# A change to a kernel

A Trainium2 kernel in Tile. Each change is traced through the code before it is run; then its result is given, and at the end why.

## The inputs

From the reference program:

~~~python
D_MODEL = 1024
BATCH = 1
SEQ = 2048
DEPTH = 1
DEC_BATCH = 8
DEC_SEQ = 8
PAST_LEN = 4096
PAGE_SIZE = 128
D_MIX = D_MODEL
HD_A = 64
H_A = (D_MIX // 2) // HD_A
D_A = H_A * HD_A
H_B = 4
DV_B = (D_MIX - D_A) // H_B
DK_B = DV_B // 2
D_B = H_B * DV_B
GATE_RANK = 16
GATE_TAU = 16.0
GLA_CHUNK = 64
DILATED = ((128, 1), (512, 4), (2048, 16))
MAX_WINDOW = 2048
BAND_BLOCK = 128
ROPE_THETA = 10000.0
EPS = 1e-6
SPLIT_SIZES = (D_A, D_A, D_A, H_B * DK_B, H_B * DK_B, D_B, GATE_RANK, D_A, D_B)
D_IN = sum(SPLIT_SIZES)
kernel_name = 'hymba_dilated_swa_gla_step'
_drawn_inputs = setup_inputs
def setup_inputs(seed: int = 0) -> dict:
    key = jax.random.key(seed)
    ks = jax.random.split(key, 13)
    win = min(MAX_WINDOW, PAST_LEN)
    nrm = lambda kk, shape, scale: scale * jax.random.normal(kk, shape, dtype=jnp.float32)
    return {
        'x_prompt': nrm(ks[0], (BATCH, SEQ, D_MODEL), 1.0),
        'x_sample': nrm(ks[1], (DEC_BATCH, DEC_SEQ, D_MODEL), 1.0),
        'cache_k_win': nrm(ks[2], (DEPTH, DEC_BATCH, win, H_A, HD_A), 1.0),
        'cache_v_win': nrm(ks[3], (DEPTH, DEC_BATCH, win, H_A, HD_A), 1.0),
        'state_gla': nrm(ks[4], (DEPTH, DEC_BATCH, H_B, DK_B, DV_B), 1.0),
        'norm_w': 1.0 + nrm(ks[5], (DEPTH, D_MODEL), 0.02),
        'w_in': nrm(ks[6], (DEPTH, D_MODEL, D_IN), D_MODEL ** -0.5),
        'w_gate_up': nrm(ks[7], (DEPTH, GATE_RANK, H_B * DK_B), GATE_RANK ** -0.5),
        'b_gate': nrm(ks[8], (DEPTH, H_B * DK_B), 0.1),
        'q_norm_w': 1.0 + nrm(ks[9], (DEPTH, HD_A), 0.02),
        'k_norm_w': 1.0 + nrm(ks[10], (DEPTH, HD_A), 0.02),
        'gla_norm_w': 1.0 + nrm(ks[11], (DEPTH, DV_B), 0.02),
        'w_out': nrm(ks[12], (DEPTH, D_MIX, D_MODEL), D_MIX ** -0.5),
    }
def setup_inputs(seed=0):
    import zlib
    import numpy as np
    out = dict(_drawn_inputs(seed))
    spreads = {}
    factors = {'q_norm_w': 62.511, 'gla_norm_w': 18.548}
    for name, (base, spread) in spreads.items():
        noise = np.random.default_rng([zlib.crc32(name.encode()), seed]).standard_normal(out[name].shape)
        drawn = base * np.exp(spread * noise) if base else spread * noise
        out[name] = __import__('jax').numpy.asarray(drawn.astype(out[name].dtype))
    for name, factor in factors.items():
        out[name] = (out[name] * factor).astype(out[name].dtype)
    return out
~~~

## The kernel

This version passes the check below. Parts that the changes do not touch are left out, as marked.

~~~python
from contextlib import ExitStack
import concourse.bass as bass
import concourse.tile as tile
from concourse import mybir
from concourse._compat import with_exitstack
F32 = mybir.dt.float32
F32R = mybir.dt.float32r
F16 = mybir.dt.float16
BF16 = mybir.dt.bfloat16
I32 = mybir.dt.int32
AF = mybir.ActivationFunctionType
ALU = mybir.AluOpType
AX = mybir.AxisListType
PSUM = bass.MemoryType.PSUM
DRAM = bass.MemoryType.DRAM
P = 128
D = 1024
KT = D // P
NH = 8
HD = 64
S = 2048
NT = S // P
NS = 64
EPS = 1e-6
BIG = 3.0e38
LEVELS = [1, 2, 4, 8, 16, 32, 64]
# ... lines 27 to 33 left out
BLOCKS = {
# ... lines 35 to 43 left out
def tile_hymba(ctx: ExitStack, tc: tile.TileContext, A: dict):
    nc = tc.nc
    PE, ACT, DVE, POOL, SP = nc.tensor, nc.scalar, nc.vector, nc.gpsimd, nc.sync
# ... lines 47 to 50 left out
    RT = S + NS
# ... lines 52 to 56 left out
    vb_d = scratch("vb_d", RT, 512)
    gb_d = scratch("gb_d", RT, 512)
    ga_d = scratch("ga_d", RT, 512)
    ob_d = scratch("ob_d", RT, 512)
# ... lines 61 to 67 left out
    qp_d = dram.tile([S, 2 * NH * HD], F16, name="qp_d")
    vp_d = dram.tile([S, 2 * NH * HD], F16, name="vp_d")
    x_p = A["x_prompt"].rearrange("b s d -> (b s) d")
    x_s = A["x_sample"].rearrange("b s d -> (b s) d")
    w_in = A["w_in"][0]
    w_out = A["w_out"][0]
    y_p = A["y_prompt"].rearrange("b s d -> (b s) d")
    y_s = A["y_sample"].rearrange("b s d -> (b s) d")
    kw_p = A["k_win_prompt"].rearrange("l b s h d -> (l b s) (h d)")
    vw_p = A["v_win_prompt"].rearrange("l b s h d -> (l b s) (h d)")
    kn_s = A["k_new_sample"].rearrange("l b s h d -> (l b s) (h d)")
    vn_s = A["v_new_sample"].rearrange("l b s h d -> (l b s) (h d)")
    cp = ctx.enter_context(tc.tile_pool(name="const", bufs=1))
    def const(name, shape, src, dt=F32, eng=None):
        t = cp.tile(shape, dt, name=name)
        (eng or SP).dma_start(t[:], src)
        return t
    ident = const("ident", [P, P], A["c_ident"])
    nw = const("nw", [P, KT], A["norm_w"][0].rearrange("(k p) -> p k", p=P))
    ident64 = cp.tile([P, 64], F32, name="ident64")
    for r0 in (0, 64):
        DVE.tensor_scalar(
            ident64[r0 : r0 + 64], ident[r0 : r0 + 64, r0 : r0 + 64], 0.125, None, ALU.mult
# ... lines 91 to 95 left out
    def rsqrt(pool, out, ss, scale, n, w, tag, factor=1.0, eng=None):
# ... lines 97 to 99 left out
        (eng or DVE).tensor_scalar(v[:n], ss, scale, EPS, ALU.mult, ALU.add)
# ... lines 101 to 103 left out
        half = -0.5 / factor**2
        if w == 1:
            DVE.tensor_scalar(a[:n], r[:n], r[:n], half, ALU.mult, ALU.mult)
            DVE.tensor_scalar(a[:n], a[:n], v[:n], 1.5, ALU.mult, ALU.add)
            DVE.tensor_scalar(out, a[:n], r[:n], None, ALU.mult)
            return
        if eng is not None:
            eng.tensor_tensor(a[:n], r[:n], r[:n], ALU.mult)
            eng.tensor_tensor(a[:n], a[:n], v[:n], ALU.mult)
            eng.tensor_scalar(a[:n], a[:n], half, 1.5, ALU.mult, ALU.add)
            eng.tensor_tensor(out, a[:n], r[:n], ALU.mult)
            return
        DVE.tensor_tensor(a[:n], r[:n], r[:n], ALU.mult)
# ... lines 117 to 123 stand in the diff
        def load(self):
            gl = self.pools[0]
# ... lines 126 to 131 stand in the diff
            gl, gt, ps_t, ps_s, ps_p = self.pools
            n, C, nch, tagp, zqk, zg = self.n, self.C, self.nch, self.tagp, self.zqk, self.zg
            prod = gt.tile([P, nch, 256], F32, name=f"prod_{tagp}", tag="gt", bufs=2)
            POOL.tensor_tensor(prod[:C], zqk[:C, :, 0:256], zqk[:C, :, 256:512], ALU.mult)
            dd = gt.tile([P, nch * 4], F32, name=f"dd_{tagp}", tag="dd")
# ... lines 137 to 152 stand in the diff
                PE.transpose(pg[:16, c * C : (c + 1) * C], zg[:C, c, :], ident[:C, :C])
            ACT.activation(gT[:16, :], pg[:16, :n], AF.Copy)
            for c in range(nch):
                pt = ps_p.tile([P, 512], F32, name=f"ptg_{tagp}_{c}", tag="PT")
                for i in range(4):
                    PE.transpose(
                        pt[:, i * C : (i + 1) * C], zqk[:C, c, i * P : (i + 1) * P], ident[:C, :C]
                    )
                pv = pt[:, : 4 * C].rearrange("p (a c) -> p a c", a=4)
                ACT.activation(
                    qT[:, :, c * C : (c + 1) * C], pv[:, 0:2, :], AF.Copy, scale=0.125
                )
                ACT.activation(kT[:, :, c * C : (c + 1) * C], pv[:, 2:4, :], AF.Copy)
            self.gT = gT
        def decay(self):
            gl, gt, ps_t, ps_s, ps_p = self.pools
            n, tagp, gT = self.n, self.tagp, self.gT
            u = ps_p.tile([P, 512], F32, name=f"u_{tagp}", tag="PT")
            for p in range(2):
                PE.matmul(
                    u[:, p * n : (p + 1) * n], self.st["wgu"][:, p * P : (p + 1) * P], gT[:, :],
                    start=True, stop=True,
                )
            la = gt.tile([P, 2, n], F32, name=f"la_{tagp}", tag="gt", bufs=2)
            laf = la[:].rearrange("p a c -> p (a c)")
            ACT.activation(laf, u[:, : 2 * n], AF.Abs)
# ... lines 179 to 190 stand in the diff
            halves = lambda f: f.rearrange("p (m two B) -> p m two B", two=2, B=B)
            M = n // B
            bv = halves(self.b[:].rearrange("p a c -> p (a c)"))
            D = gt.tile([P, 2 * n], F32, name=f"D_{self.tagp}_{B}", tag="D", bufs=2)
            dv = halves(D[:])
            POOL.tensor_tensor(
                dv, bv, bv[:, :, 0:1, B - 1 : B].to_broadcast([P, M, 2, B]), ALU.subtract
            )
            E = st["E"][li % 2]
            ev = E[:, :, :n].rearrange("p i (m B) -> p i m B", B=B)
            for i, (rows, half) in enumerate(
                ((slice(0, P), 0), (slice(0, 64), 1), (slice(64, P), 1))
            ):
                ACT.activation(
                    ev[rows, i], dv[rows, :, half, :], AF.Exp, scale=(2 * half - 1) / 16.0
                )
            ks, qbd = st["ks"][li % 3], st["qbd"][li % 3]
            kv, qv = (halves(f.rearrange("p a c -> p (a c)")) for f in (self.kT, self.qT))
            DVE.tensor_tensor(
                halves(ks[:, : 2 * n])[:, :, 0, :], kv[:, :, 0, :], ev[:, 0], ALU.mult
            )
            DVE.tensor_tensor(
                qbd[:, :, :n].rearrange("p i (m B) -> p i m B", B=B),
                qv[:, :, 1, :].unsqueeze(1).to_broadcast([P, 2, M, B]), ev[:, 1:3], ALU.mult,
            )
        def back(self, li):
            st, n, C, nch, B = self.st, self.n, self.C, self.nch, self.levels[li]
            ps_s, Ac = self.pools[3], self.Ac
            ks, qbd = st["ks"][li % 3], st["qbd"][li % 3]
            sc = ps_s.tile([P, 512], F32, name=f"sc_{self.tagp}_{B}", tag="S")
            if B == 64:
                for c in range(nch):
                    for p in range(2):
                        PE.matmul(
                            sc[:64, (c * 2 + p) * P : (c * 2 + p + 1) * P],
                            ks[:, p * n + c * C : p * n + c * C + 64],
                            qbd[:, :, (p * nch + c) * 64 : (p * nch + c + 1) * 64],
                            start=True, stop=True,
                        )
                ACT.activation(
                    self.full[0:64, :, 64:], sc[:64].rearrange("p (g t) -> p g t", t=64), AF.Copy
                )
                return
            for c in range(nch):
                for p in range(2):
                    o = (c * 2 + p) * 64
                    for k0 in range(0, C, 64):
                        PE.matmul(
                            sc[k0 : k0 + 64, o : o + 64],
                            ks[:, p * n + c * C + k0 : p * n + c * C + k0 + 64],
                            qbd[:, :, p * (n // 2) + (c * C + k0) // 2 :][:, :, :32],
                            start=True, stop=True,
                        )
            DVE.copy_predicated(
                Ac[:C].rearrange("p g (m two B) -> p g m two B", two=2, B=B)[:, :, :, 1, :],
                self.mask[:C, li].bitcast(I32).unsqueeze(1)
                .to_broadcast([C, nch * 4, 32]).rearrange("p g (m B) -> p g m B", B=B),
# ... lines 248 to 254 stand in the diff
        def filled(self):
            for k0 in (0, 64):
                ACT.activation(
                    self.full[k0 : k0 + 64, :, k0 : k0 + 64], self.Ac[k0 : k0 + 64], AF.Copy
                )
        def decayed(self, seg):
            gt, n, tagp = self.pools[1], self.n, self.tagp
            m = 2 * n // seg
            kd = self.kd = gt.tile([P, 2, n], F32, name=f"kd_{tagp}", tag="gt", bufs=2)
            bv = self.b[:].rearrange("p a c -> p (a c)").rearrange("p (m s) -> p m s", s=seg)
            POOL.tensor_tensor(
                kd[:].rearrange("p a c -> p (a c)").rearrange("p (m s) -> p m s", s=seg),
                bv[:, :, seg - 1 : seg].to_broadcast([P, m, seg]), bv, ALU.subtract,
            )
# ... lines 269 to 275 stand in the diff
                    o = (c * 2 + p) * P
                    PE.transpose(pt[:C, o : o + P], kd[:, p, c * C : (c + 1) * C], ident[:])
            kdt = self.kdt = gt.tile([P, nch, 256], F32, name=f"kdt_{self.tagp}", tag="kdt", bufs=1)
            DVE.tensor_copy(kdt[:C].rearrange("p c f -> p (c f)"), pt[:C, : nch * 256])
    def gla_out(gt, O, n, row0, tagp, ss):
        ob = gt.tile([P, 512], F32, name=f"ob_{tagp}", tag="ob", bufs=2)
        ACT.activation(ob[:n], O[:n], AF.Copy)
        SP.dma_start(ob_d[row0 : row0 + n, :], ob[:n])
        for h in range(4):
            jk = gt.tile([P, P], BF16, name=f"obq_{tagp}_{h}", tag="obq", bufs=2)
            ACT.activation(
                jk[:n], ob[:n, h * P : (h + 1) * P], AF.Square, accum_out=ss[:n, h : h + 1]
            )
    cnt = [0]
    def evac(out, in_):
        cnt[0] += 1
        if cnt[0] % 2:
            ACT.activation(out, in_, AF.Copy)
# ... lines 294 to 297 left out
    def chain(*gens):
        for g in gens:
            yield from g
    WAIT = object()
    def weave(*parts, until=()):
        until = list(until or parts)
        parts = list(parts)
        for p in parts:
            p.append(0)
        while any(any(q is p for p in parts) for q in until):
            for p in sorted(parts, key=lambda p: (p[2] + 0.5) / p[1]):
                r = next(p[0], parts)
                if r is not WAIT:
                    break
            p[2] += 1
            if r is parts:
                parts = [q for q in parts if q is not p]
        return [[g, n - done] for g, n, done in parts]
    ck, cv = (A[n_][0].rearrange("b w h d -> b w (h d)") for n_ in ("cache_k_win", "cache_v_win"))
    W = S
    with ExitStack() as c1:
        ps_Y, ps_S, ps_P, ps_O = (
            c1.enter_context(tc.tile_pool(name=f"ps_{n}", bufs=2, space=PSUM)) for n in "YSPO"
        )
        kp = c1.enter_context(tc.tile_pool(name="p1c", bufs=1))
        sm = c1.enter_context(tc.tile_pool(name="sm", bufs=2))
        wp = c1.enter_context(tc.tile_pool(name="wp", bufs=3))
        c_in, c_dot, c_first, c_att, c_b3 = (ExitStack() for _ in range(5))
        def right(stack, name, bufs):
            return stack.enter_context(
                tc.tile_pool(name=name, bufs=bufs, side="right", reuse_waits="tile")
            )
        wr = right(c_in, "wr", 4)
        zp = right(c_in, "zp", 2)
# ... lines 332 to 339 left out
        ap_ = c_att.enter_context(tc.tile_pool(name="ap", bufs=2))
        vp = c_att.enter_context(tc.tile_pool(name="vp", bufs=11))
        def const1(name, shape, src, dt=F32):
# ... lines 343 to 358 left out
        def attend(tag, nh, nb, scores, mask, vf, nmf, denf, OT, pre=None, post=None, neg=-1.0):
# ... lines 360 to 362 left out
                s_ps = ps_S.tile([P, 512], F32, name=f"s_{tag}", tag="S")
# ... lines 364 to 415 left out
        def fetch(t):
            n = NS if t == "s" else P
            if t in (0, 1, 2, 3):
                if t % 2 == 0:
                    early.append(ap_.tile([P, 2, D], F32, name=f"x_{t}", tag="qq"))
# ... lines 421 to 429 left out
        def prep(t):
# ... lines 431 to 443 left out
            jk = zp.tile([P, D], BF16, name=f"jk_{u}", tag="z1")
# ... lines 445 to 463 left out
            for half in range(2):
# ... lines 465 to 471 left out
                h = hi[:, 4 * half : 4 * half + 4, :]
                ACT.activation(h, ptv, AF.Copy)
                DVE.tensor_tensor(
                    lo[:, 4 * half : 4 * half + 4, :], ptv, h, ALU.subtract
# ... lines 476 to 485 left out
        def spread_max(v, tag):
# ... lines 487 to 490 left out
            PE.matmul(
                pt[:, P : P + 1], ident[:1, :1].to_broadcast([1, P]), m[:], start=True, stop=True
# ... lines 493 to 495 left out
        def load_w(name, between=(), behind=()):
            if name in ("o0", "o1"):
                src, c0, n, rows, sh = w_out, 512 * int(name[1]), 512, nwo, 1.0
            else:
                src, (c0, n), rows, sh = w_in, BLOCKS[name], nw, H_SCALE
            raws = []
            mx = sm.tile([P, KT], F32, name=f"wm_{name}", tag="wm")
            for k in range(KT):
                if k % 2 == 0:
                    pair = wr.tile([P, 2, 528], F32, name=f"wr_{name}_{k}", tag="wr")
                raw = pair[:, k % 2]
                SP.dma_start(raw[:, :n], src[k * P : (k + 1) * P, c0 : c0 + n])
                raws.append(raw)
                if k == KT // 2 - 1:
                    for f in between:
                        fetch(f)
            for f in behind:
                fetch(f)
            exact = name == "v"
            for k in range(KT):
                if exact:
                    DVE.tensor_reduce(
# ... lines 518 to 524 stand in the diff
                    )
                yield
            if exact:
                DVE.tensor_tensor(mx[:], mx[:], nwa[:], ALU.mult)
            m1 = sm.tile([P, 1], F32, name=f"w1_{name}", tag="w1")
            DVE.tensor_reduce(m1[:], mx[:], AX.X, ALU.max)
            pw = kp.tile([P, 1], F32, name=f"pw_{name}")
            DVE.tensor_scalar(
                pw[:], spread_max(m1[:], name), 2.0**-80 if exact else 2.0**-120, None, ALU.max
            )
            if not exact:
# ... lines 536 to 546 left out
            for k in range(KT):
                h, l = w[:, 0, k, :n], w[:, 1, k, :n]
                ACT.activation(h, raws[k][:, :n], AF.Copy, scale=nws[:, k : k + 1])
# ... lines 550 to 555 left out
        def at_once(gen):
            for _ in gen:
                pass
        gmax = {n_: kp.tile([P, NT + 1], F32, name=f"gmax_{n_}") for n_ in "ab"}
        heads = {}
        def qk_take(nm_, i, g, z, inv, n, t, row0):
            if i == 0:
                zs = xp.tile([P, 2, 512], F32, name=f"zs_{nm_}_{t}", tag="zs", bufs=1)
                ss = sm.tile([P, 2 * NH], F32, name=f"qs_{nm_}_{t}", tag="qs")
                cs = sm.tile([P, 2, 64], F32, name=f"cs_{nm_}_{t}", tag="cs")
                SP.dma_start(cs[:n], A["c_rope"][row0 : row0 + n])
                heads[t] = zs, ss, cs
            zs, ss, cs = heads[t]
            sq = zp.tile([P, 512], F32, name=f"sq_{nm_}_{t}", tag="z1")
            ACT.activation(sq[:n], z, AF.Square, scale=inv[:n])
            ACT.activation(zs[:n, i], z, AF.Copy, scale=inv[:n])
# ... lines 572 to 576 left out
        def qk_post(names, n, t):
# ... lines 578 to 589 left out
            t2 = zp.tile([P, 2, 512], F32, name=f"t2_{tag}", tag="z4", bufs=1)
            z4 = zs[:n, :g].rearrange("p g (h two d) -> p g h two d", two=2, d=32)
# ... lines 592 to 611 left out
        def post(name, z, inv, n, t):
            done.add((name, t))
            row0 = S if t == "s" else t * P
            rows = slice(row0, row0 + n)
            if name == "qkb":
                o = zp.tile([P, 512], F32, name=f"zq_{t}", tag="z1")
# ... lines 618 to 620 left out
                o = zp.tile([P, 512], F32, name=f"zg0_{t}", tag="z1")
# ... lines 622 to 625 left out
                o = zp.tile([P, 512], F32, name=f"zg1_{t}", tag="z1")
# ... lines 627 to 636 left out
            elif name == "v":
# ... lines 638 to 645 left out
                src = z.rearrange("p (h d) -> p h d", h=NH)
# ... lines 647 to 654 left out
        def qk_store(nm_, o, n, t, rows):
# ... lines 656 to 663 left out
            src = o.rearrange("p (h d) -> p h d", h=NH)
# ... lines 665 to 681 left out
            a = zp.tile([P, 2, 512], F32, name=f"za_{cnt[0]}", tag="z4", bufs=1)[:NS, 0]
# ... lines 683 to 694 left out
        def queries(m, pp):
            q = qs_[m, pp] = ap_.tile([P, 2, 4, 512], F16, name=f"qq_{m}_{pp}", tag="qq")
            for a in range(4):
                r0 = 512 * m + P * a
# ... lines 699 to 701 left out
        def unit(m, pp, br, x):
# ... lines 703 to 712 left out
            T = {}
# ... lines 714 to 735 left out
            def OT(i):
                if "O" not in T:
                    T["O"] = ps_O.tile([P, 512], F32, name=f"O_{br}_{m}_{pp}_{x}", tag="O")
# ... lines 739 to 773 left out
        def branch3(r):
            T = T3[r]
# ... lines 776 to 788 left out
            def OT(a, i):
                if ("O", a) not in T:
                    T["O", a] = ps_O.tile([P, 512], F32, name=f"O3_{r}_{a}", tag="O")
# ... lines 792 to 854 left out
        for n_ in gmax:
# ... lines 856 to 877 left out
        for nm_, src in (("q", A["q_norm_w"]), ("k", A["k_norm_w"])):
# ... lines 879 to 892 left out
        for n_, c_ in (("q", Q_SCALE), ("k", K_SCALE)):
# ... lines 894 to 929 left out
        def project(name, tiles):
            w, inv = loaded[name]
            _, ncol = BLOCKS[name]
# ... lines 933 to 962 left out
        def first(m):
# ... lines 964 to 977 left out
            for t in tiles:
                for name in "vqk":
                    if (name, t) == ("q", 15):
                        at_once(load_w("qkb"))
                    yield from project(name, [t])
# ... lines 983 to 987 left out
            if m == 1:
                for name in "qk":
                    yield from project(name, ["s"])
        for m in range(4):
            for _ in first(m):
                credit += 3 * rate
                while credit >= 1:
# ... lines 995 to 1004 left out
        c_first.close()
        order = {"qkb": [12, 13, 14, 15, *range(12)]}
        order.update((n_, list(range(NT))) for n_ in ("g", "gb"))
        uses = [(n_, t) for n_ in order for t in order[n_]]
        ahead.update((u, uses[i + 3][1]) for i, u in enumerate(uses[:-3]) if i)
# ... lines 1010 to 1012 left out
        def attention():
            while pump():
                yield
        def rest(*names):
            for t in ["s"] + order[names[0]]:
                for name in names:
                    yield from project(name, [t])
        def dots():
            while side:
                side.popleft()()
                yield
        att = [attention(), 5.2 * len(work)]
        host = [rest("qkb"), steps("qkb")]
        weave(host, att, [chain(load_w("g"), load_w("vb")), 4 * KT], [dots(), len(side) + 3])
        c_b3.close()
# ... lines 1028 to 1059 stand in the diff
        mixed = set()
        ob_ss = kp.tile([P, 4 * (NT + 1)], F32, name="ob_ss")
        POOL.memset(ob_ss[:], 1.0)
        def at_heads(t):
            c = 0 if t == "s" else 4 * (t + 1)
            return ob_ss[:, c : c + 4]
        def chunk(core, gc):
            c, r0 = gc % 2, gc * P
            ebv = core.eb[:].rearrange("p a (c s) -> p a c s", s=P)
            vb = vbs.pop(gc)
            old, new = Sbd[gc % 2], Sbd[(gc + 1) % 2]
            U = ps_O.tile([P, 512], F32, name=f"U_{gc}", tag="O")
            for h in range(4):
                p, j = divmod(h, 2)
                PE.matmul(
                    U[64 * j : 64 * j + 64, p * P : (p + 1) * P],
                    core.kdt[:, c, 64 * h : 64 * h + 64], vb[:, h * P : (h + 1) * P],
                    start=True, stop=True,
                )
            O = ps_O.tile([P, 512], F32, name=f"O_{gc}", tag="O")
            for p in range(2):
                if gc:
                    PE.matmul(
                        O[:, p * 256 : (p + 1) * 256], core.qe[:, p, c * P : (c + 1) * P],
                        old[:, p, :], start=True, stop=False,
                    )
                for j in range(2):
                    h = 2 * p + j
                    PE.matmul(
                        O[:, h * P : (h + 1) * P], full[:, c * 4 + h, :],
                        vb[:, h * P : (h + 1) * P], start=(gc == 0), stop=(gc == 0 or j == 1),
                    )
            for p in range(2):
                for j in range(2):
                    sl = slice(64 * j, 64 * j + 64)
                    DVE.scalar_tensor_tensor(
                        new[sl, p, j * P : (j + 1) * P], old[sl, p, j * P : (j + 1) * P],
                        ebv[sl, p, c, P - 1 : P],
                        U[sl, p * P : (p + 1) * P], ALU.mult, ALU.add,
                    )
            gla_out(gt, O, P, r0, f"c{gc}", at_heads(gc))
            mixed.add(gc)
        vbs = {}
        def fetch_vb(gc):
            vb = vbs[gc] = gl.tile([P, 512], F32, name=f"vb_{gc}", tag="vb")
            SP.dma_start(vb[:], vb_d[gc * P : (gc + 1) * P, :])
        def upto(name, t):
            while (name, t) not in done:
                yield WAIT
        def gla_prompt():
            NE, NL = S // 256, len(LEVELS)
            cores = [
# ... lines 1112 to 1119 stand in the diff
            cores[0].decay()
            yield
            for e in range(NE + 1):
                core = cores[e] if e < NE else None
                last = cores[e - 1] if e else None
                nxt = cores[e + 1] if e + 1 < NE else None
                for s in range(NL + 2):
                    if core and s < NL:
                        core.front(s)
                    if last and s == 0:
                        last.turned()
                        for c in range(2):
                            yield from upto("vb", 2 * e - 2 + c)
                            fetch_vb(2 * e - 2 + c)
                    if core and s >= 2:
                        core.back(s - 2)
                    if last and s in (1, 2):
                        chunk(last, 2 * e - 3 + s)
                    if not core:
                        if s == 2:
                            return
                        yield
                        continue
# ... lines 1143 to 1148 stand in the diff
                        nxt.decay()
                    if s == 7:
                        core.queries()
                        core.decayed(P)
                    if s == 8:
# ... lines 1154 to 1159 stand in the diff
            SP.dma_start(scn[:], A["c_scan_s"])
# ... lines 1161 to 1169 stand in the diff
            yield
            for li in range(3):
                core.front(li)
                yield
# ... lines 1174 to 1196 stand in the diff
                    SP.dma_start(
# ... lines 1198 to 1273 stand in the diff
            SP.dma_start(
                A["state_gla_prompt"][0, 0, h], fin[64 * j : 64 * j + 64, p, j * P : (j + 1) * P]
            )
        c_gla.close()
        cb = c1.enter_context(tc.tile_pool(name="cb", bufs=2, reuse_waits="tile"))
        cb1 = c1.enter_context(tc.tile_pool(name="cb1", bufs=1, reuse_waits="tile"))
        place = lambda t: slice(0, 1) if t == "s" else slice(t + 1, t + 2)
        p2, smx, smxa = (cb1.tile([P, NT + 1], F32, name=n_) for n_ in ("p2", "smx", "smxa"))
        va = cb1.tile([P, 2], F32, name="va")
        for i, c_ in enumerate((2048.0 / M_SCALE, 1.0 / (P_SCALE * W_SCALE * H_SCALE * V_SCALE))):
            DVE.tensor_scalar(va[:, i : i + 1], powers["v"][:], c_, None, ALU.mult)
        ob_rs = cb1.tile([P, 4 * (NT + 1)], F32, name="ob_rs")
        rsqrt(cb1, ob_rs[:], ob_ss[:], 1.0 / 128.0, P, 4 * (NT + 1), "ob")
# ... lines 1287 to 1294 left out
        def gates(t, n, rows):
            pool, tag = (cb1, "zs") if t == "s" else (cb, "z")
            z = pool.tile([P, 2, 512], F32, name=f"zl_{t}", tag=tag)
            for i, src in enumerate((ga_d, gb_d)):
                SP.dma_start(z[:n, i], src[rows, :])
# ... lines 1300 to 1304 left out
            for i, n_ in enumerate("ab"):
                DVE.tensor_tensor_reduce(
                    z[:n, i], z[:n, i], a[:n, i], 1.0, 0.28, ALU.mult, ALU.max,
                    gmax[n_][:n, place(t)],
# ... lines 1309 to 1311 left out
        def normed(t, n, rows):
            pool, tag = (cb1, "obs") if t == "s" else (cb, "ob")
            ob = pool.tile([P, 512], F32, name=f"obl_{t}", tag=tag)
            SP.dma_start(ob[:n], ob_d[rows, :])
            c = 0 if t == "s" else 4 * (t + 1)
            for h in range(4):
                s = slice(h * P, (h + 1) * P)
                ACT.activation(ob[:n, s], ob[:n, s], AF.Copy, scale=ob_rs[:n, c + h : c + h + 1])
            return ob
# ... lines 1321 to 1327 left out
        def turned(tag, mt):
            mhl = cb.tile([P, 2, KT, P], F16, name=f"mh_{tag}", tag="mh")
            for a in range(2):
                pt = ps_S.tile([P, KT, P], F16, name=f"tm_{tag}_{a}", tag="S")
                for k in range(KT):
                    PE.transpose(pt[:, k, :], mt[:, a, k * P : (k + 1) * P], ident16[:])
                ACT.activation(mhl[:, a], pt[:], AF.Copy)
            return mhl[:, 0], mhl[:, 1]
# ... lines 1336 to 1383 left out
        def combine(t):
# ... lines 1385 to 1390 left out
            ob = normed(t, P, rows)
# ... lines 1392 to 1469 left out
        ss1 = right(c1, "ss1", 1)
# ... lines 1471 to 1482 left out
        def sample_new():
            for nm_, src in (("q", q_d), ("k", k_d)):
                x = ssk.tile([NS, 512], F32, name=f"ls_{nm_}", tag="k1")
# ... lines 1486 to 1495 left out
                else:
                    qv = qx[:].rearrange("p a b (t k) -> p a (b t) k", k=4)
                    for j in range(2):
                        js = slice(64 * j, 64 * j + 64)
                        for i in range(2):
                            DVE.tensor_copy(qv[js, i::2, :, 2 * i + j], ptv[js, i::2])
        def sample_pair(bp):
            Sc = ss1.tile([P, 2, 128], F32, name=f"Sc_{bp}", tag="Sc")
# ... lines 1504 to 1506 left out
            R = ps_O.tile([P, 512], F32, name=f"R_{bp}", tag="O")
            Scg = ss1.tile([P, 4, 2, 32], F32, name=f"Scg_{bp}", tag="Scg")
# ... lines 1509 to 1530 left out
                k1 = ssk.tile([P, 512], F32, name=f"k1_{b}", tag="k1")
# ... lines 1532 to 1542 left out
            sm_ = ss1.tile([P, 448], F32, name=f"sm_{bp}", tag="smask")
            SP.dma_start(sm_[:], A["c_smask"][bp])
            mc = ss1.tile([P, 64], F32, name=f"mc_{bp}", tag="smc")
# ... lines 1546 to 1551 left out
            ACT.activation(
                pr[:, :384], pr[:, :384], AF.Exp, bias=sml[:, 0:1], scale=-1.0,
                accum_out=sml[:, 1:2],
# ... lines 1555 to 1562 left out
            T = ps_P.tile([P, 512], F32, name=f"T_{bp}", tag="PT")
# ... lines 1564 to 1581 left out
            OS = ps_O.tile([P, 512], F32, name=f"OS_{bp}", tag="O")
# ... lines 1583 to 1591 left out
            src = [(
# ... lines 1593 to 1608 left out
                v = ssk.tile([P, 2, 2, 512], F32, name=f"sv_{bp}_{i}", tag="sv", bufs=3)
# ... lines 1610 to 1623 left out
            for u in range(2):
                r0 = NS * u + 16 * bp
# ... lines 1626 to 1687 left out
        same = (2 * bp + bb)[:, None] == kb[None, :]
# ... lines 1689 to 1709 left out
    for name, shape in _OUTS:
# ... lines 1711 to 1717 left out
~~~

## The check

Each version is built for the chip and then run in the instruction-level simulator with its race detector on. The run must end, and the outputs must be finite and agree with the reference within bounds. A version can fail by a data race, a semaphore race, a deadlock, NaN or inf, wrong values, a read of memory that it has not written, or a refusal by the build. The simulator fills memory that was never written with NaN and refuses most reads of bytes that still belong to an earlier tile. Tile gives a tile its slot at its first write; tiles of one tag take their slots in the order in which the code first writes them, while other ready work may be reordered; a deadlock over slots is found when the kernel is built.

## Change 1, to the kernel above

~~~diff
--- before.py
+++ after.py
@@ -117,7 +117,8 @@
         DVE.scalar_tensor_tensor(a[:n], a[:n], -0.5 / factor**2, v[:n], ALU.mult, ALU.mult)
         DVE.scalar_tensor_tensor(out, a[:n], 1.5, r[:n], ALU.add, ALU.mult)
     class gla_core:
-        def __init__(self, pools, st, row0, n, C, levels, scan_m, mask, tagp, full=None):
+        def __init__(self, pools, st, row0, n, C, levels, scan_m, mask, tagp, full=None, keep=None):
+            self.keep = keep or (pools[1], 2)
             self.pools, self.st, self.row0, self.n, self.C = pools, st, row0, n, C
             self.levels, self.scan_m, self.mask, self.tagp = levels, scan_m, mask, tagp
             self.full, self.nch = full, n // C
@@ -126,6 +127,9 @@
             row0, n, C, nch, tagp = self.row0, self.n, self.C, self.nch, self.tagp
             zqk = self.zqk = gl.tile([P, nch, 512], F32, name=f"zqk_{tagp}", tag="zqk")
             SP.dma_start(zqk[:C], zqk_d[row0 : row0 + n, :].rearrange("(c p) f -> p c f", p=C))
+        def load_gates(self):
+            gl = self.pools[0]
+            row0, n, C, nch, tagp = self.row0, self.n, self.C, self.nch, self.tagp
             zg = self.zg = gl.tile([P, nch, 16], F32, name=f"zg_{tagp}", tag="zg")
             SP.dma_start(zg[:C], zg_d[row0 : row0 + n, :].rearrange("(c p) f -> p c f", p=C))
         def turn(self):
@@ -137,16 +141,19 @@
             DVE.tensor_reduce(
                 dd[:C], prod[:C].rearrange("p c (h d) -> p (c h) d", d=64), AX.X, ALU.add
             )
-            Ac = self.Ac = gt.tile([P, nch * 4, 64], F32, name=f"Ac_{tagp}", tag="A", bufs=2)
+            keep, two = self.keep
+            Ac = self.Ac = keep.tile(
+                [P, nch * 4, 64], F32, name=f"Ac_{tagp}", tag="A", bufs=two
+            )
             POOL.tensor_tensor(
                 Ac[:C],
                 ident64[:C].unsqueeze(1).to_broadcast([C, nch * 4, 64]),
                 dd[:C].unsqueeze(2).to_broadcast([C, nch * 4, 64]),
                 ALU.mult,
             )
-            kq = gt.tile([P, 2, 2, n], F32, name=f"kq_{tagp}", tag="kqg", bufs=2)
+            kq = keep.tile([P, 2, 2, n], F32, name=f"kq_{tagp}", tag="kqg", bufs=two)
             kT, qT = self.kT, self.qT = kq[:, 0], kq[:, 1]
-            gT = gt.tile([17, n], F32, name=f"gT_{tagp}", tag="gT", bufs=2)
+            gT = keep.tile([17, n], F32, name=f"gT_{tagp}", tag="gT", bufs=two)
             POOL.memset(gT[:], 1.0)
             pg = ps_p.tile([P, 512], F32, name=f"pg_{tagp}", tag="PT")
             for c in range(nch):
@@ -179,12 +186,13 @@
             ACT.activation(laf, laf, AF.Exp, scale=-1.0)
             ACT.activation(laf, laf, AF.Ln, bias=ones[:])
             DVE.scalar_tensor_tensor(laf, u[:, : 2 * n], 0.0, laf, ALU.min, ALU.subtract)
-            b = self.b = gt.tile([P, 2, n], F32, name=f"b_{tagp}", tag="bg", bufs=2)
+            keep, two = self.keep
+            b = self.b = keep.tile([P, 2, n], F32, name=f"b_{tagp}", tag="bg", bufs=two)
             for p in range(2):
                 DVE.tensor_tensor_scan(
                     b[:, p, :], self.scan_m[:, :n], la[:, p, :], 0.0, ALU.mult, ALU.add
                 )
-            eb = self.eb = gt.tile([P, 2, n], F32, name=f"eb_{tagp}", tag="eb", bufs=2)
+            eb = self.eb = keep.tile([P, 2, n], F32, name=f"eb_{tagp}", tag="eb", bufs=two)
             ACT.activation(eb[:], b[:], AF.Exp, scale=1.0 / 16.0)
         def front(self, li):
             gt, st, n, B = self.pools[1], self.st, self.n, self.levels[li]
@@ -248,7 +256,7 @@
                 sc[:C, : nch * 128].rearrange("p (g m B) -> p g m B", g=nch * 4, B=B),
             )
         def queries(self):
-            qe = self.qe = self.pools[1].tile(
+            qe = self.qe = self.keep[0].tile(
                 [P, 2, self.n], F32, name=f"qe_{self.tagp}", tag="qe", bufs=1
             )
             POOL.tensor_tensor(qe[:], self.qT, self.eb[:], ALU.mult)
@@ -269,7 +277,7 @@
             ACT.activation(kd[:], kd[:], AF.Exp, scale=1.0 / 16.0)
             POOL.tensor_tensor(kd[:], kd[:], self.kT, ALU.mult)
         def turned(self):
-            gt, ps_t, C, nch, kd = self.pools[1], self.pools[2], self.C, self.nch, self.kd
+            gt, ps_t, C, nch, kd = self.keep[0], self.pools[2], self.C, self.nch, self.kd
             pt = ps_t.tile([P, 512], F32, name=f"ptk_{self.tagp}", tag="O")
             for c in range(nch):
                 for p in range(2):
@@ -518,7 +526,11 @@
                         mx[:, k : k + 1], raws[k][:, :n], AX.X, ALU.max, apply_absolute_value=True
                     )
                 else:
-                    jk = zp.tile([P, D], BF16, name=f"jw_{name}_{k}", tag="z1")
+                    tag = {} if name in ("q", "k", "qkb") else {"bufs": 1}
+                    jk = zp.tile(
+                        [P, 2 * D if tag else D], BF16, name=f"jw_{name}_{k}",
+                        tag="z4" if tag else "z1", **tag,
+                    )
                     ACT.activation(
                         jk[:, :n], raws[k][:, :n], AF.Square, scale=rows[:, k : k + 1],
                         accum_out=mx[:, k : k + 1],
@@ -1028,32 +1040,31 @@
         c_dot.close()
         c_att.close()
         c_gla = ExitStack()
-        gl = c_gla.enter_context(tc.tile_pool(name="gl", bufs=2, reuse_waits="tile"))
-        gt = c_gla.enter_context(tc.tile_pool(name="gt", bufs=1, reuse_waits="tile"))
-        gst = c_gla.enter_context(tc.tile_pool(name="gst", bufs=1, reuse_waits="tile"))
+        gst, gl, gt, gc = (
+            c_gla.enter_context(tc.tile_pool(name=n_, bufs=b_, reuse_waits="tile"))
+            for n_, b_ in (("gst", 1), ("gl", 2), ("gt", 1), ("gc", 1))
+        )
         gpools = (gl, gt, ps_O, ps_S, ps_P)
-        def const2(name, shape, src, dt=F32):
-            t = gst.tile(shape, dt, name=name)
-            SP.dma_start(t[:], src)
-            return t
-        masks = gst.tile([P, len(LEVELS), 32], F32, name="gmask")
-        for r0 in (0, 64):
-            SP.dma_start(
-                masks[r0 : r0 + 64], A["c_gmask"][r0 : r0 + 64, :, r0 // 2 : r0 // 2 + 32]
-            )
-        scan_m = const2("scan_m", [P, 256], A["c_scan"])
-        wgu = gst.tile([17, 256], F32, name="wgu")
-        SP.dma_start(wgu[:16, :], A["w_gate_up"][0])
-        SP.dma_start(wgu[16:17, :], A["b_gate"])
+        masks = gc.tile([P, len(LEVELS), 32], F32, name="gmask")
+        scan_m = gc.tile([P, 256], F32, name="scan_m")
+        wgu = gc.tile([17, 256], F32, name="wgu")
+        def gla_tables():
+            SP.dma_start(wgu[:16, :], A["w_gate_up"][0])
+            SP.dma_start(wgu[16:17, :], A["b_gate"])
+            SP.dma_start(scan_m[:], A["c_scan"])
+            for r0 in (0, 64):
+                SP.dma_start(
+                    masks[r0 : r0 + 64], A["c_gmask"][r0 : r0 + 64, :, r0 // 2 : r0 // 2 + 32]
+                )
         Sbd = []
         st = {"wgu": wgu, "E": [], "ks": [], "qbd": []}
-        for lst, nm_, shape, m in (
-            (st["E"], "E", [P, 3, 256], 2), (st["ks"], "ks", [P, 512], 3),
-            (st["qbd"], "qbd", [P, 2, 256], 3), (Sbd, "Sbd", [P, 2, 256], 2),
+        for lst, nm_, shape, m, eng in (
+            (st["E"], "E", [P, 3, 256], 2, DVE), (st["ks"], "ks", [P, 512], 3, DVE),
+            (st["qbd"], "qbd", [P, 2, 256], 3, DVE), (Sbd, "Sbd", [P, 2, 256], 2, POOL),
         ):
             for i in range(m):
                 t = gst.tile(shape, F32, name=f"{nm_}{i}")
-                POOL.memset(t[:], 0.0)
+                eng.memset(t[:], 0.0)
                 lst.append(t)
         full = gst.tile([P, 8, P], F32, name="full")
         POOL.memset(full[:], 0.0)
@@ -1112,8 +1123,10 @@
                 gla_core(gpools, st, 256 * e, 256, P, LEVELS, scan_m, masks, f"e{e}", full)
                 for e in range(NE)
             ]
+            cores[0].load()
             yield from upto("g0", 1)
-            cores[0].load()
+            cores[0].load_gates()
+            gla_tables()
             yield
             cores[0].turn()
             yield
@@ -1143,6 +1156,7 @@
                     if s == 3 and nxt:
                         yield from upto("g0", 2 * e + 3)
                         nxt.load()
+                        nxt.load_gates()
                     if s == 5 and nxt:
                         nxt.turn()
                     if s == 6 and nxt:
@@ -1154,6 +1168,8 @@
                         core.filled()
                     yield
         def sample_gla():
+            while "dots" not in mixed:
+                yield WAIT
             c_sg = ExitStack()
             g1 = c_sg.enter_context(tc.tile_pool(name="sg1", bufs=1, reuse_waits="tile"))
             scn = g1.tile([P, NS], F32, name="scan_s")
@@ -1161,9 +1177,21 @@
             bm = g1.tile([NS, 8], F32, name="bm")
             SP.dma_start(bm[:], A["c_bm"])
             yield from upto("g0", "s")
-            core = gla_core(gpools, st, S, NS, NS, LEVELS[:3], scn, masks, "smp")
+            yield from upto("vb", "s")
+            vb = g1.tile([NS, 512], F32, name="vb_s")
+            SP.dma_start(vb[:], vb_d[S : S + NS, :])
+            own = g1.tile([P, 512], F32, name="own", tag="vx")
+            DVE.memset(own[:], 0.0)
+            E, ks, qbd = (
+                own[:, 0:192].rearrange("p (i c) -> p i c", i=3), own[:, 192:320],
+                own[:, 320:448].rearrange("p (i c) -> p i c", i=2),
+            )
+            own = {"wgu": wgu, "E": [E] * 2, "ks": [ks] * 3, "qbd": [qbd] * 3}
+            core = gla_core(
+                gpools, own, S, NS, NS, LEVELS[:3], scn, masks, "smp", keep=(g1, 1)
+            )
             core.load()
-            yield
+            core.load_gates()
             core.turn()
             yield
             core.decay()
@@ -1174,23 +1202,18 @@
                 core.back(li)
             core.queries()
             core.decayed(8)
+            core.turned()
             yield
-            core.turned()
-            yield from upto("vb", "s")
             qe, eb, kdt, Am = core.qe, core.eb, core.kdt, core.Ac
-            vb = gl.tile([P, 512], F32, name="vb_s", tag="vb")
-            SP.dma_start(vb[:NS], vb_d[S : S + NS, :])
-            qxs = g1.tile([P, 2, 8, 72], F32, name="qxs")
-            POOL.memset(qxs[:], 0.0)
-            for p in range(2):
-                POOL.tensor_copy(
-                    qxs[:, p, :, 0:8], qe[:, p, :].rearrange("p (b t) -> p b t", t=8)
-                )
-            O = ps_O.tile([P, 512], F32, name="O_s", tag="O")
             s0 = A["state_gla"][0]
             so = A["state_gla_sample"][0]
             ebv = eb[:].rearrange("p a (b t) -> p a b t", t=8)
             for p in range(2):
+                qxs = g1.tile([P, 8, 72], F32, name=f"qxs_{p}", tag="qxs")
+                POOL.memset(qxs[:], 0.0)
+                POOL.tensor_copy(
+                    qxs[:, :, 0:8], qe[:, p, :].rearrange("p (b t) -> p b t", t=8)
+                )
                 S0 = g1.tile([P, 8, 256], F32, name=f"S0_{p}", tag="S0")
                 POOL.memset(S0[:], 0.0)
                 for j in range(2):
@@ -1198,76 +1221,87 @@
                         S0[64 * j : 64 * j + 64, :, j * P : (j + 1) * P],
                         s0[:, 2 * p + j].rearrange("b k v -> k b v"),
                     )
-                qxp = qxs[:, p].rearrange("p b s -> p (b s)")
+                yield
+                qxp = qxs[:].rearrange("p b s -> p (b s)")
+                O = ps_O.tile([P, 512], F32, name=f"O_s{p}", tag="O")
                 for bt in range(8):
                     PE.matmul(
-                        O[:NS, p * 256 : (p + 1) * 256], qxp[:, 64 * bt : 64 * bt + 64],
+                        O[:NS, 0:256], qxp[:, 64 * bt : 64 * bt + 64],
                         S0[:, bt, :], start=(bt == 0), stop=False,
                     )
                 for j in range(2):
                     h = 2 * p + j
                     PE.matmul(
-                        O[:NS, h * P : (h + 1) * P], Am[:NS, h, :],
-                        vb[:NS, h * P : (h + 1) * P], start=False, stop=(j == 1),
+                        O[:NS, j * P : (j + 1) * P], Am[:NS, h, :],
+                        vb[:, h * P : (h + 1) * P], start=False, stop=(j == 1),
+                    )
+                ob = g1.tile([NS, 256], F32, name=f"ob_s{p}", tag="ob")
+                ACT.activation(ob[:], O[:NS, 0:256], AF.Copy)
+                SP.dma_start(ob_d[S : S + NS, p * 256 : (p + 1) * 256], ob[:])
+                for j in range(2):
+                    h = 2 * p + j
+                    jk = gt.tile([P, P], BF16, name=f"obq_s{h}", tag="obq", bufs=2)
+                    ACT.activation(
+                        jk[:NS], ob[:, j * P : (j + 1) * P], AF.Square,
+                        accum_out=at_heads("s")[:NS, h : h + 1],
                     )
                 yield
-                Us = [
-                    pool.tile([P, 512], F32, name=f"U_s{p}{q}", tag=tag)
-                    for q, (pool, tag) in enumerate(((ps_O, "O"), (ps_S, "S")))
-                ]
                 for j in range(2):
-                    yield
                     h = 2 * p + j
                     js = slice(64 * j, 64 * j + 64)
-                    vx = g1.tile([NS, 8, P], F32, name=f"vx_{h}", tag="vx", bufs=1)
-                    POOL.tensor_tensor(
-                        vx[:],
-                        vb[:NS, h * P : (h + 1) * P].unsqueeze(1).to_broadcast([NS, 8, P]),
-                        bm[:].unsqueeze(2).to_broadcast([NS, 8, P]), ALU.mult,
-                    )
                     sd = S0[js, :, j * P : (j + 1) * P]
-                    POOL.tensor_tensor(
-                        sd, sd, ebv[js, p, :, 7:8].to_broadcast([64, 8, P]), ALU.mult
-                    )
                     for q in range(2):
+                        sq = sd[:, 4 * q : 4 * q + 4, :]
+                        vx = g1.tile([NS, 4, P], F32, name=f"vx_{h}_{q}", tag="vx")
+                        POOL.tensor_tensor(
+                            vx[:],
+                            vb[:, h * P : (h + 1) * P].unsqueeze(1).to_broadcast([NS, 4, P]),
+                            bm[:, 4 * q : 4 * q + 4].unsqueeze(2).to_broadcast([NS, 4, P]),
+                            ALU.mult,
+                        )
+                        POOL.tensor_tensor(
+                            sq, sq,
+                            ebv[js, p, 4 * q : 4 * q + 4, 7:8].to_broadcast([64, 4, P]), ALU.mult
+                        )
+                        U = ps_O.tile([P, 512], F32, name=f"U_s{h}{q}", tag="O")
                         PE.matmul(
-                            Us[q][js], kdt[:NS, 0, 64 * h : 64 * h + 64],
-                            vx[:, 4 * q : 4 * q + 4, :], start=True, stop=True,
+                            U[js], kdt[:NS, 0, 64 * h : 64 * h + 64], vx[:], start=True, stop=True
                         )
                         DVE.tensor_tensor(
-                            sd[:, 4 * q : 4 * q + 4, :], sd[:, 4 * q : 4 * q + 4, :],
-                            Us[q][js].rearrange("p (b v) -> p b v", b=4), ALU.add,
+                            sq, sq, U[js].rearrange("p (b v) -> p b v", b=4), ALU.add
                         )
+                        yield
                     SP.dma_start(so[:, h].rearrange("b k v -> k b v"), sd)
-            gla_out(gt, O, NS, S, "smp", at_heads("s"))
-            mixed.add("s")
             c_sg.close()
             yield
         c_sk = ExitStack()
         def late_dots():
-            for _ in range(3):
+            for _ in range(7):
                 yield
-            while "s" not in mixed:
-                yield WAIT
             sk_state["pool"] = c_sk.enter_context(
                 tc.tile_pool(name="sk3", bufs=2, reuse_waits="tile")
             )
             for f in scores_of(range(6, 8)):
                 f()
                 yield
-        gla_all = [chain(sample_gla(), gla_prompt()), 74]
-        late = [late_dots(), 17]
+            c_sk.close()
+            mixed.add("dots")
+        def beginning():
+            for _ in range(18):
+                yield
+        gla_all = [chain(beginning(), gla_prompt()), 64]
+        late = [late_dots(), 25]
         host = [rest("g", "vb"), steps("g") + steps("vb")]
         fetch = [load_w("gb"), 2 * KT + 1]
         left = weave(host, gla_all, fetch, late, until=[host, fetch])
-        late = [[late[0], 5] for g, n in left if g is late[0]]
-        gla_all = [gla_all[0], 32]
+        late = [[late[0], 2] for g, n in left if g is late[0]]
+        late.append([sample_gla(), 20])
+        gla_all = [gla_all[0], 33]
         host = [rest("gb"), steps("gb")]
         fetch = [chain(load_w("o0"), load_w("o1")), 4 * KT + 2]
         left = weave(host, gla_all, fetch, *late, until=[gla_all, *late])
         assert len(left) == 2
         host, fetch = left
-        c_sk.close()
         fin = Sbd[NT % 2]
         for h in range(4):
             p, j = divmod(h, 2)
~~~

### Trace

1. The diff, in order.
   - `gla_core` gains `keep`, default `(pools[1], 2)`. It decides the pool and bufs of Ac, kq, gT, b and eb, and the pool of qe and kdt.
   - `load` is split into `load` (zqk) and `load_gates` (zg).
   - The `jw_` junk tile of `load_w` moves from tag z1 to z4 (bufs 1) for g, vb, gb, o0 and o1.
   - The gla pools are reordered and a pool `gc` added. Table loads move into `gla_tables`. Some memsets move from POOL to DVE.
   - `gla_prompt` loads zqk before its g0 wait.
   - `sample_gla` waits for "dots", has its own E/ks/qbd in one 512-column tile, one O and one qxs per p, and one U and one vx per (h, q).
   - `late_dots` no longer waits for "s" and closes `c_sk` itself. The weave counts change.

2. `keep`. For prompt cores, `keep or (pools[1], 2)` gives `(gt, 2)`, the old pool and ring everywhere, and `qe` and `kdt` still have bufs=1. For the sample it is `(g1, 1)`. Each of Ac, kq, gT, b, eb, qe, kdt is created once there, so a ring of one never rotates. Closed.

3. The junk tile. `[P, 2 * D]` BF16 is 4096 bytes, and `t2_` and `za_` at `[P, 2, 512]` F32 are 4096 bytes, so z4 does not grow. All pass bufs=1. The widest write is `jk[:, :n]` with n at most 528, and only `accum_out` matters. The tile's life is one ACT instruction. Can it cross with a held z4 tile? A z4 tile would have to stay live across a yield; the later uses of `t2_` are left out. No printed line shows a cycle.

4. First zqk load. `cores[0].load()` now precedes `upto("g0", 1)`. Who writes zqk_d? The 512-wide `zq_` tile is in the "qkb" branch of `post`, whose store line is left out. All of "qkb" is projected in the earlier `weave(host, att, ...)`, which has no `until` and so exhausts every part. zg keeps its wait through `load_gates` after `upto`. Later cores call both loads after their wait.

5. Tables. masks, scan_m and wgu are first written in `gla_tables()`, called before `cores[0].turn()` and `decay()`. The sample reads wgu and masks too. `sample_gla()` is only created for the second weave, after the prompt generator has passed `beginning` and the tables: the first weave gives it about 64 steps, and `beginning` takes 18. wgu rows 0-15 and 16 are both written. masks gets rows 0-127 through r0 = 0 and 64. The name `gc` is a parameter in `chunk` and `fetch_vb`, so the pool is not disturbed. Closed.

6. The sample's `own`. E is columns 0:192 (3 x 64), ks 192:320 (128 = 2n), qbd 320:448 (2 x 64), disjoint, and n = 64. `DVE.memset(own[:], 0.0)` covers the unwritten quadrants of E (i=1 lower rows, i=2 upper rows) and the unwritten halves of ks. Reusing ks for levels 1, 2, 4 leaves stale keys: at B=2, positions 2 mod 4 hold B=1 values. Do they leak? A key position is a partition row of sc. `copy_predicated` takes only masked pairs, so a stale row outside a first half is not selected, and its value is finite. The old ring of three had the same stale rows between levels 0 and 3. qbd is rewritten whole each level: `[:, :, :n]` with M*B = 64. In `back`, p=1 reads columns 32:64 and ks 64:128, in range. RAW and WAR on one tile are ordered by Tile.

7. Tag vx in g1 with bufs=1: own first, then vx_0_0 and on. Last reader of own is `core.back(2)`, before the first vx write in code. Own is 2048 bytes and vx `[NS, 4, P]` is 2048. Each vx is read by one matmul before the next vx is written. No cycle.

8. Tags shared by sample and prompt now that they interleave. Tag "gt" has two slots: prod, la, kd. The prompt's kd is held from s == 7 to `last.turned()` at the next s == 0. The sample's prod, la and kd are each finished inside one step, kd because `core.turned()` now follows `decayed(8)` with no yield. That is one held and one passing tile: it fits two slots. D is finished within `front`. zqk and zg: the prompt holds one from s = 3 to 5, the sample loads and turns in one step. obq is one instruction long.

9. PSUM. Prompt tiles U, O and pt do not live across a yield, and neither do `O_s{p}` (written, copied, then yield) and `U_s{h}{q}` (matmul, DVE add, then yield). O_s: bt=0 has start=True over `O[:NS, 0:256]`, later matmuls add, and the two Am matmuls fall on columns 0:128 and 128:256 with start=False. The PSUM page of the Trainium skill says a matmul without the first flag adds where the bit is set, and the bits are set by bt=0. The whole group precedes the copy. U[js] is 512 fp32, one bank, for partitions 0-63 or 64-127.

10. Sample data. qxs block b sits at 72b; for bt the 64-wide window holds 72bt..72bt+7, that is local 8bt..8bt+7, and for bt=7 it is 504..511 inside 448..511. S0 is read by the O matmuls before POOL scales it in code; that WAR is tracked. `ebv[js, p, 4q:4q+4, 7:8]` is [64,4,1] and broadcasts. POOL touches only SBUF here. ob_d gets columns 0:256 and 256:512, and ob_ss columns 0-3 on 64 rows, all four h. `so[:, h]` is stored after both q.

11. Pool stack. `late_dots` opens sk3 on the left, closes it, then adds "dots"; sg1 opens only after that. sg1 closes before `c_gla.close()`. Last in, first out holds. sg1 holds about 21 KB against about 17 KB before; sk3's size and the right side are left out, so no total can be formed.

12. Weave counts and `assert len(left) == 2`. gla_prompt yields 3 + 8*9 + 2 = 77, plus 18 = 95. At weight 64 the first weave does about 64, leaving 31; it ends at key 31.5/33 = 0.955. In the first weave the g0 waits are met: e=3, s=3 is step 51 of 64, 0.8 of 17 tiles, past tile 9. The sample yields 1+1+3+1+2*6+1 = 19 and ends at 19.5/20 = 0.975. host ends near 1 if `steps` is exact. fetch has weight 34: if `load_w` yields 16 times, it ends at 32.5/34 = 0.956, before the sample, and the assert would fail; with 17 yields each it ends at 1.01. Its second loop (lines 550-555) and lines 536-546 are left out. This stays open and cannot rest on an unseen line.

13. late_dots. Weight 25, 7 yields plus the hidden number of dots. If it ends in the first weave the filter gives an empty list. If one yield or none is left, weight 2 lets it finish early in the second. With two or more left it would end at key 1.25 or later, which the hidden count decides.

14. Weighing. No printed line gives a race, an unwritten read or a slot cycle. The riskiest new access is the shared ks/qbd/E tile, closed by `DVE.memset(own[:], 0.0)` and the mask in `copy_predicated`. The remaining risk is the build-time assert and space, both on hidden lines. The forecast is a pass.

Verdict before the run: it passes the check (chance of passing: 74 in 100).

### Result

The version passed the check. It also gave the right result on a Trainium2 chip.

## Why change 1 passed

A near version deadlocked:

~~~text
DeadlockException: Deadlock detected!
Tile vb_13_13220 (needed by I-13221, InstDMACopy from kernel.py::1111) is waiting for a slot of tag 'vb' of pool 'gl' (bufs=2); all of that tag's slots are held by vb_12_13218, vb_s_13096.
Tile eb_e7_13081 (needed by I-13082, InstActivation from kernel.py::191) is waiting for a slot of tag 'eb' of pool 'gt' (bufs=2); all of that tag's slots are held by eb_e6_12591, eb_smp_12684.
Tile kdt_e6_13216 (needed by I-13217, InstTensorCopy from kernel.py::282) is waiting for a slot of tag 'kdt' of pool 'gt' (bufs=1); all of that tag's slots are held by kdt_smp_13094.
[cut]
~~~

From that version to this one (the hunks that bear on the fault; 8 others are left out):

~~~diff
--- before.py
+++ after.py
@@ -118,5 +118,6 @@
         DVE.scalar_tensor_tensor(out, a[:n], 1.5, r[:n], ALU.add, ALU.mult)
     class gla_core:
-        def __init__(self, pools, st, row0, n, C, levels, scan_m, mask, tagp, full=None):
+        def __init__(self, pools, st, row0, n, C, levels, scan_m, mask, tagp, full=None, keep=None):
+            self.keep = keep or (pools[1], 2)
             self.pools, self.st, self.row0, self.n, self.C = pools, st, row0, n, C
             self.levels, self.scan_m, self.mask, self.tagp = levels, scan_m, mask, tagp
@@ -183,10 +187,11 @@
             ACT.activation(laf, laf, AF.Ln, bias=ones[:])
             DVE.scalar_tensor_tensor(laf, u[:, : 2 * n], 0.0, laf, ALU.min, ALU.subtract)
-            b = self.b = gt.tile([P, 2, n], F32, name=f"b_{tagp}", tag="bg", bufs=2)
+            keep, two = self.keep
+            b = self.b = keep.tile([P, 2, n], F32, name=f"b_{tagp}", tag="bg", bufs=two)
             for p in range(2):
                 DVE.tensor_tensor_scan(
                     b[:, p, :], self.scan_m[:, :n], la[:, p, :], 0.0, ALU.mult, ALU.add
                 )
-            eb = self.eb = gt.tile([P, 2, n], F32, name=f"eb_{tagp}", tag="eb", bufs=2)
+            eb = self.eb = keep.tile([P, 2, n], F32, name=f"eb_{tagp}", tag="eb", bufs=two)
             ACT.activation(eb[:], b[:], AF.Exp, scale=1.0 / 16.0)
         def front(self, li):
@@ -273,5 +278,5 @@
             POOL.tensor_tensor(kd[:], kd[:], self.kT, ALU.mult)
         def turned(self):
-            gt, ps_t, C, nch, kd = self.pools[1], self.pools[2], self.C, self.nch, self.kd
+            gt, ps_t, C, nch, kd = self.keep[0], self.pools[2], self.C, self.nch, self.kd
             pt = ps_t.tile([P, 512], F32, name=f"ptk_{self.tagp}", tag="O")
             for c in range(nch):
@@ -1173,8 +1178,19 @@
             SP.dma_start(bm[:], A["c_bm"])
             yield from upto("g0", "s")
-            core = gla_core(gpools, st, S, NS, NS, LEVELS[:3], scn, masks, "smp")
+            yield from upto("vb", "s")
+            vb = g1.tile([NS, 512], F32, name="vb_s")
+            SP.dma_start(vb[:], vb_d[S : S + NS, :])
+            own = g1.tile([P, 512], F32, name="own", tag="vx")
+            DVE.memset(own[:], 0.0)
+            E, ks, qbd = (
+                own[:, 0:192].rearrange("p (i c) -> p i c", i=3), own[:, 192:320],
+                own[:, 320:448].rearrange("p (i c) -> p i c", i=2),
+            )
+            own = {"wgu": wgu, "E": [E] * 2, "ks": [ks] * 3, "qbd": [qbd] * 3}
+            core = gla_core(
+                gpools, own, S, NS, NS, LEVELS[:3], scn, masks, "smp", keep=(g1, 1)
+            )
             core.load()
             core.load_gates()
-            yield
             core.turn()
             yield
@@ -1187,21 +1203,16 @@
             core.queries()
             core.decayed(8)
+            core.turned()
             yield
-            core.turned()
-            yield from upto("vb", "s")
             qe, eb, kdt, Am = core.qe, core.eb, core.kdt, core.Ac
-            vb = gl.tile([P, 512], F32, name="vb_s", tag="vb")
-            SP.dma_start(vb[:NS], vb_d[S : S + NS, :])
-            qxs = g1.tile([P, 2, 8, 72], F32, name="qxs")
-            POOL.memset(qxs[:], 0.0)
-            for p in range(2):
-                POOL.tensor_copy(
-                    qxs[:, p, :, 0:8], qe[:, p, :].rearrange("p (b t) -> p b t", t=8)
-                )
-            ob = g1.tile([NS, 512], F32, name="ob_smp")
             s0 = A["state_gla"][0]
             so = A["state_gla_sample"][0]
             ebv = eb[:].rearrange("p a (b t) -> p a b t", t=8)
             for p in range(2):
+                qxs = g1.tile([P, 8, 72], F32, name=f"qxs_{p}", tag="qxs")
+                POOL.memset(qxs[:], 0.0)
+                POOL.tensor_copy(
+                    qxs[:, :, 0:8], qe[:, p, :].rearrange("p (b t) -> p b t", t=8)
+                )
                 S0 = g1.tile([P, 8, 256], F32, name=f"S0_{p}", tag="S0")
                 POOL.memset(S0[:], 0.0)
~~~

The easiest break was two interleaved generators sharing slot rings that the prompt already fills. The prompt as written fills two `eb` slots: `nxt.decay()` at s == 6 writes the next core's `eb`, in code order before the current one is read by `chunk` a block later. It fills two `vb` slots, since in the code both fetches precede the chunks, and it takes the only `kdt` slot at each `turned()`.

The sample reads `eb`, `kdt` and `vb` until its last head, across many yields. In the near version these came from the same rings. The message shows `eb_smp` beside `eb_e6` with `eb_e7` waiting, `vb_s` beside `vb_12` with `vb_13` waiting, and `kdt_smp` holding the one slot that `kdt_e6` needs. Likely the sample's last readers stood behind the waiting prompt instructions; the cut message does not print that edge.

Here `keep=(g1, 1)`, used in `decay` and `turned`, and `vb = g1.tile([NS, 512], ...)` take the sample out of those rings. What it still borrows from `gl` and `gt` (`zqk`, `zg`, `dd`, `D`, `obq`, the `gt` tag) is used up between two yields, for example from `core.load()` to `turn()` and from `decayed(8)` to `turned()`. The deciding rule comes from the message (a tile waits while all slots of its tag are held) and the bufs counts in the code. The old kernel shared the rings too, but `chain(sample_gla(), gla_prompt())` ran the sample first.

The trace in hindsight. The forecast was right. Steps 2 and 8 decided it: the long-lived sample tiles sit in `g1`, and the shared `gt`, `zqk` and `zg` slots suffice for one held and one passing tile. Recounted: 77 + 18 = 95 prompt steps, 19 sample yields, 20,768 bytes in sg1 against 17,184. Step 2 only said the new ring never rotates, not that the old shared one would block, and step 14 ranked the `own` tile as riskiest instead of the shared slots. The pass settles the doubts about the assert, `late_dots` and space. Steps 3, 4, 11, 12 and 13 leaned on left-out lines, and so did step 6 for the contents of the mask.

To carry over. When two generators that ran in sequence are interleaved, count for every shared tag the tiles each holds across a yield; if one already fills all bufs and the other's last readers can stand behind its waiting instructions, give the other's long-lived tiles slots of their own, as here in another pool.
